# A change to a kernel

A Trainium2 kernel in Tile. Each change is traced through the code before it is run; then its result is given, and at the end why.

## The inputs

From the reference program:

~~~python
D_MODEL = 1024
BATCH = 1
SEQ = 256
DEPTH = 1
MIX_WIDTH = D_MODEL
FNET_WIDTH = MIX_WIDTH // 2
FNET_GROUPS = 4
FNET_GROUP_DIM = FNET_WIDTH // FNET_GROUPS
HEAD_DIM = 64
N_Q_HEADS = (MIX_WIDTH - FNET_WIDTH) // HEAD_DIM
N_KV_HEADS = 2
GQA_GROUP = N_Q_HEADS // N_KV_HEADS
ATTN_WIDTH = N_Q_HEADS * HEAD_DIM
KV_WIDTH = N_KV_HEADS * HEAD_DIM
IN_WIDTH = FNET_WIDTH + ATTN_WIDTH + 2 * KV_WIDTH
D_FF = 2752
GRID_W = 64
AXIS_DIM = HEAD_DIM // 2
ROPE_THETA = 10000.0
Q_BLOCK = 128
EPS = 1e-6
DEPTH_2 = 2
N_A = DEPTH_2 // 2
N_B = DEPTH_2 - N_A
CONV_W = 3
N_HEADS = 8
HEAD_DIM_2 = D_MODEL // N_HEADS
BLOCK = 256
TOPK = 3
Q_CHUNK = 32
ROT_DIM = HEAD_DIM_2 // 4
ROPE_THETA_2 = 500000.0
MEM_LEN = 256
MEM_HEADS = 4
MEM_HEAD_DIM = D_MODEL // MEM_HEADS
D_FF_2 = ((8 * D_MODEL + 3 * 256 - 1) // (3 * 256)) * 256
_drawn_inputs = setup_inputs
def setup_inputs(seed=0):
    out = dict(first_inputs(seed))
    for name, value in second_inputs(seed + 1).items():
        if name != "x":
            out[name + "_2"] = value
    return out
def setup_inputs(seed=0):
    import zlib
    import numpy as np
    out = dict(_drawn_inputs(seed))
    spreads = {}
    factors = {'fnet_b': 2.73,
     'q_norm': 8.0,
     'k_norm': 8.0,
     'norm_mem_2': 8.0,
     'norm_memkv_2': 8.0,
     'norm_ffn_2': 3.566,
     'norm_final_2': 2.799,
     'kv_norm_2': 8.0}
    for name, (base, spread) in spreads.items():
        noise = np.random.default_rng([zlib.crc32(name.encode()), seed]).standard_normal(out[name].shape)
        drawn = base * np.exp(spread * noise) if base else spread * noise
        out[name] = __import__('jax').numpy.asarray(drawn.astype(out[name].dtype))
    for name, factor in factors.items():
        out[name] = (out[name] * factor).astype(out[name].dtype)
    return out
~~~

## The kernel

This version passes the check below. Parts that the changes do not touch are left out, as marked.

~~~python
import fractions
import math
from contextlib import ExitStack
import numpy as np
import concourse.bass as bass
import concourse.tile as tile
from concourse import mybir
F32 = mybir.dt.float32
F32R = mybir.dt.float32r
BF16 = mybir.dt.bfloat16
I32 = mybir.dt.int32
AF = mybir.ActivationFunctionType
ALU = mybir.AluOpType
AX = mybir.AxisListType
PSUM = bass.MemoryType.PSUM
P = 128
T = 256
D = 1024
KB = D // P
EPS = 1e-6
NEG = -3.0e38
MM, AT, FB = 4, 3, 1
TB, WR, WS = 6, 6, 4
WARM, WARM_AFTER = 32, 200
HOLD = 0.5
TCK = dict()
# ... lines 27 to 32 left out
INS = [
# ... lines 34 to 39 left out
def shape_constants():
# ... lines 41 to 49 left out
    inv = inv.astype(np.float32)
    rows = np.repeat(np.arange(4, dtype=np.float32), 64)
    cols = np.tile(np.arange(64, dtype=np.float32), 4)
    ang = np.stack([rows[:, None] * inv[None, :], cols[:, None] * inv[None, :]], 1).astype(np.float64)
    cs, sn = np.cos(ang), np.sin(ang)
    tab = np.stack([np.stack([cs, cs], 2), np.stack([sn, -sn], 2)], 1)
    c["rope1"] = tab.reshape(256, 128).astype(np.float32)
    c["invf"] = np.array([float.fromhex(v) for v in INV_FREQ_2], np.float32).reshape(1, 16)
    k = np.arange(128)
    c["causal"] = np.where(k[None, :] <= k[:, None], 0.0, NEG).astype(np.float32)
    c["ident"] = np.eye(128, dtype=np.float32)
    return c
ENGINES = ("sync", "tensor", "vector", "scalar", "gpsimd")
DMA_NS_PER_BYTE = 1.0 / 360.0
TABLES = {AF.Silu: 1, AF.Exp: 2, AF.Sin: 3}
class Buf:
    def __init__(self, plan, pool, shape, dt, tag, bufs, psum):
        self.plan, self.pool, self.shape, self.dt, self.tag, self.bufs, self.psum = plan, pool, shape, dt, tag, bufs, psum
        self.key = tag
        self.parts = shape[1] if not psum and len(shape) > 2 and shape[1] <= 4 else 1
        self.writer = [None] * self.parts
        self.readers = [[] for _ in range(self.parts)]
        self.tile = None
        self.ops = 0
        self.turn = None
        self.slot = self.first = None
    def view(self):
        return View(self, self.plan.proto(self.shape, self.dt), (), None)
    def place(self):
        if self.tile is None:
            tag = f"{self.tag}_{self.slot}"
            self.tile = self.pool.tile(list(self.shape), self.dt, name=self.plan.name(tag), tag=tag, bufs=1)
        return self.tile
class View:
    def __init__(self, buf, ap, chain, part):
        self.buf, self.ap, self.chain, self.part = buf, ap, chain, part
        self.shape, self.dtype = ap.shape, ap.dtype
    def _then(self, name, *a, **k):
        part = self.part
        if name == "__getitem__" and not self.chain and self.buf.parts > 1 and isinstance(a[0], tuple) and len(a[0]) > 1:
            part = a[0][1]
        return View(self.buf, getattr(self.ap, name)(*a, **k), self.chain + ((name, a, k),), part)
    def __getitem__(self, i):
        return self._then("__getitem__", i)
    def rearrange(self, p, **k):
        return self._then("rearrange", p, **k)
    def to_broadcast(self, s):
        return self._then("to_broadcast", s)
    def bitcast(self, dt):
        return self._then("bitcast", dt)
    def parts(self):
        r = range(self.buf.parts)
        if self.part is None:
            return r
        return (self.part,) if isinstance(self.part, int) else r[self.part]
    def real(self):
        ap = self.buf.place()
        for name, a, k in self.chain:
            ap = getattr(ap, name)(*a, **k)
        return ap
class Op:
    __slots__ = ("i", "eng", "method", "args", "kw", "preds", "succs", "wait", "ready", "dur", "done", "allocs", "bufs", "prio",
                 "table", "nbytes", "start")
def free_size(v):
    n = 1
    for x in v.shape[1:]:
        n *= x
    return n
class Engine:
    def __init__(self, plan, name):
        self.plan, self.name = plan, name
    def __getattr__(self, method):
        def call(*args, **kw):
            self.plan.record(self.name, method, args, kw)
        return call
class Plan:
    def __init__(self, nc):
        import concourse.bacc as bacc
        self.real = nc
        self.scratch = bacc.Bacc("TRN2", target_bir_lowering=False, num_devices=1)
        self.protos = {}
        self.ops = []
        self.n = 0
        self.offset = 0
        self.queues = {}
        for e in ENGINES:
            setattr(self, e, Engine(self, e))
    def name(self, s):
        self.n += 1
        return f"{s}_{self.n}"
    def proto(self, shape, dt):
        k = (tuple(shape), str(dt))
        if k not in self.protos:
            self.protos[k] = self.scratch.dram_tensor(f"proto{len(self.protos)}", tuple(shape), dt, kind="ExternalInput").ap()
        return self.protos[k]
    def tile(self, pool, shape, dt, tag, bufs, psum=False):
        return Buf(self, pool, tuple(shape), dt, tag, bufs, psum).view()
    def cost(self, op, outs, ins):
        o = outs[0] if outs else None
        e, m = op.eng, op.method
        if m == "dma_start":
            return {"sync": 565, "scalar": 667, "gpsimd": 1050}[e]
        n = free_size(o)
        psum = any(v.buf.psum for v in ins)
        if e == "tensor":
            if m == "transpose":
                return 109
            rate = 4.0 if ins[1].dtype == F32 else 4.0 if ins[1].dtype == F32R and n < 256 else 1.0
            return max(rate * n / 2.4, 107 if rate > 1 else 0) + 2.3
        if e == "scalar":
            t = (51 if psum else 93) + n / 1.2
            for k in ("scale", "bias", "accum_out"):
                t += 93 if isinstance(op.kw.get(k), View) else 0
            return t
        if e == "gpsimd":
            return 300 + 165 * n if n <= 32 else 200 + 2 * n
        if m == "tensor_reduce":
            n = free_size(ins[0])
        fast = m in ("tensor_copy", "tensor_scalar") and not psum
        t = 68 + n / (1.92 if fast else 0.96)
        if m in ("tensor_scalar", "scalar_tensor_tensor") and len(ins) > (1 if m == "tensor_scalar" else 2):
            t += 62
        return t + (8 * n if m == "reciprocal" else 0)
    def record(self, eng, method, args, kw):
        op = Op()
        op.i, op.eng, op.method, op.args, op.kw = len(self.ops), eng, method, args, kw
        vs = [a for a in list(args) + list(kw.values()) if isinstance(a, View)]
        first = args[0]
        outs = [first] if isinstance(first, View) else []
        if isinstance(kw.get("accum_out"), View):
            outs.append(kw["accum_out"])
        ins = [v for v in vs if not any(v is o for o in outs)]
        op.preds, op.succs, op.allocs = {}, [], []
        op.prio = op.i + self.offset
        op.table = TABLES.get(args[2], 0) if method == "activation" else 0
        op.nbytes = 0
        if method == "dma_start":
            v = (outs or ins)[0]
            op.nbytes = v.shape[0] * free_size(v) * 4
        op.dur = self.cost(op, outs, ins)
        def after(p):
            if p is not None and p is not op:
                op.preds[p.i] = p
        for v in ins:
            for k in v.parts():
                after(v.buf.writer[k])
                v.buf.readers[k].append(op)
        for v in outs:
            b = v.buf
# ... lines 199 to 204 left out
            for k in v.parts():
                after(b.writer[k])
                for p in b.readers[k]:
                    after(p)
                b.writer[k], b.readers[k] = op, []
        op.bufs = {id(v.buf): v.buf for v in vs}
        for b in op.bufs.values():
            b.ops += 1
        self.ops.append(op)
    def latency(self, a, b):
        if a.method == "dma_start":
            return 0
        if a.eng == b.eng:
            return 0 if a.eng == "tensor" else 130
        if b.eng == "tensor":
            return 250
        return {"tensor": 197, "vector": 130, "scalar": 148, "gpsimd": 75}.get(a.eng, 100)
    def schedule(self):
        import heapq
        ops = self.ops
        for op in ops:
            op.wait, op.ready = len(op.preds), 0.0
            for p in op.preds.values():
                p.succs.append(op)
        free = {k: list(range(q[0])) for k, q in self.queues.items()}
        turn = {k: 0 for k in self.queues}
        pending = {e: [] for e in ENGINES}
        avail = {e: [] for e in ENGINES}
        until = {e: 0.0 for e in ENGINES}
        events = [0.0]
        frees = []
        dma_free, table = 0.0, 0
        left = {}
        last = {}
        for op in ops:
            if not op.wait:
                heapq.heappush(pending[op.eng], (0.0, op.prio, op.i))
        count = 0
        order = []
        parked = {}
        early = {k: set() for k in self.queues}
        def open_for(b):
            return len(free[b.key]) > b.turn - turn[b.key] - sum(t < b.turn for t in early[b.key])
        def unpark(key):
            for x in parked.pop(key, ()):
                heapq.heappush(avail[x.eng], (x.prio, x.i))
        while events:
            now = heapq.heappop(events)
            while events and events[0] <= now:
                heapq.heappop(events)
            while frees and frees[0][0] <= now:
                b = heapq.heappop(frees)[-1]
                free[b.key].append(b.slot)
                unpark(b.key)
            moved = True
            while moved:
                moved = False
                for e in ENGINES:
                    if until[e] > now:
                        continue
                    p, a = pending[e], avail[e]
                    while p and p[0][0] <= now:
                        _, pr, i = heapq.heappop(p)
                        heapq.heappush(a, (pr, i))
                    op = None
                    while a:
                        op = ops[heapq.heappop(a)[1]]
                        for b in op.bufs.values():
                            if b.slot is None and (b.first is not op or not open_for(b)):
                                parked.setdefault(b.key, []).append(op)
                                op = None
                                break
                        if op is not None:
                            break
                    if op is None:
                        continue
                    if op.dur > 500 and e in ("vector", "scalar"):
                        soon = [r for r, pr, _ in p if pr < op.prio and r < now + HOLD * op.dur]
                        if soon:
                            heapq.heappush(a, (op.prio, op.i))
                            heapq.heappush(events, min(soon))
                            continue
                    moved = True
                    for b in op.allocs:
                        b.slot = free[b.key].pop(0)
                        early[b.key].add(b.turn)
                        while turn[b.key] in early[b.key]:
                            early[b.key].remove(turn[b.key])
                            turn[b.key] += 1
                        unpark(b.key)
                    dur = op.dur
                    if op.table and op.table != table:
                        dur += 1283
                        table = op.table
                    op.start = now
                    until[e] = now + dur
                    op.done = now + dur
                    if op.nbytes:
                        dma_free = max(dma_free, now + 1150) + op.nbytes * DMA_NS_PER_BYTE
                        op.done = dma_free + 900
                    heapq.heappush(events, until[e])
                    order.append(op)
                    count += 1
                    for b in op.bufs.values():
                        k = id(b)
                        left[k] = left.get(k, b.ops) - 1
                        last[k] = max(last.get(k, 0.0), op.done)
                        if not left[k]:
                            heapq.heappush(frees, (last[k] + 150, count, b.turn, b.tag, b))
                            heapq.heappush(events, last[k] + 150)
                    for s in op.succs:
                        s.wait -= 1
                        s.ready = max(s.ready, op.done + self.latency(op, s))
                        if not s.wait:
                            heapq.heappush(pending[s.eng], (s.ready, s.prio, s.i))
                            heapq.heappush(events, s.ready)
        assert count == len(ops), (count, len(ops))
        self.time = max(op.done for op in order)
        return order
    def issue(self, order):
        real = lambda a: a.real() if isinstance(a, View) else a
        for op in order:
            f = getattr(getattr(self.real, op.eng), op.method)
            f(*[real(a) for a in op.args], **{k: real(v) for k, v in op.kw.items()})
class Norm:
    def __init__(self, X, r, rb, post=()):
        self.X, self.r, self.rb, self.post = X, r, rb, list(post)
def halves(pairs):
    return [(h[:, i], l[:, i]) for h, l in pairs for i in range(2)]
class Net:
    def __init__(self, ctx, tc, d, c, out, dbg=None, upto=99):
        self.tc, self.nc, self.d, self.c, self.out, self.dbg = tc, Plan(tc.nc), d, c, out, dbg or {}
        self.upto = upto
        pool = lambda name, **k: ctx.enter_context(tc.tile_pool(name=name, bufs=1, **k))
        self.cst = pool("cst")
        self.xp = pool("xp")
        self.hp = pool("hp")
        self.wp = pool("wp")
        self.tp = pool("tp")
        self.kp = pool("kp")
        self.ps = pool("ps", space=PSUM)
        self.first, self.lows, self.filled = [], [], {}
    def new(self, pool, shape, dt, tag, bufs=1, psum=False):
        return self.nc.tile(pool, shape, dt, tag, bufs, psum)
    def const(self, shape, tag, dt=F32):
        return self.new(self.cst, shape, dt, tag)
    def bank(self, tag, bufs):
        return self.new(self.ps, [P, 2, T], F32, tag, bufs, True)
    def mm(self):
        return self.bank("mm", MM)
    def at(self):
        return self.bank("at", AT)
    def h(self, shape=(P, 2, T), dt=F32):
        return self.new(self.hp, shape, dt, "h", 23)
    def t(self, shape=(P, 2, T), dt=F32):
        return self.new(self.tp, shape, dt, "t", TB)
    def s(self, shape, dt=F32):
        tag, bufs = ("s8", 24) if int(np.prod(shape[1:])) <= 8 else ("s32", 8)
        return self.new(self.tp, shape, dt, tag, bufs)
    def copy(self, o, i, scale=None):
        if scale is None:
            self.nc.scalar.activation(o, i, AF.Copy)
        else:
            self.nc.scalar.activation(o, i, AF.Copy, scale=scale)
    def tt(self, o, a, b, op):
        self.nc.vector.tensor_tensor(o, a, b, op)
    def stt(self, o, a, s, b, op0, op1):
        self.nc.vector.scalar_tensor_tensor(o, a, s, b, op0=op0, op1=op1)
    def split(self, src, shape=(P, 2, T)):
        hi, lo = self.h(shape, F32R), self.h(shape, F32R)
        self.copy(hi, src)
        self.tt(lo, src, hi.bitcast(F32), ALU.subtract)
        return hi, lo
    def mm3(self, o, wh, wl, xh, xl, start, stop):
        mm = self.nc.tensor.matmul
        mm(o, wh, xh, start=start, stop=False, skip_group_check=True)
        mm(o, wl, xh, start=False, stop=False, skip_group_check=True)
        mm(o, wh, xl, start=False, stop=stop, skip_group_check=True)
    def row2(self, rb):
        return rb[:, None, :].to_broadcast([P, 2, T])
    def turn(self, o, i):
        self.nc.tensor.transpose(o, i, self.ident)
    def piece(self, k, *parts):
        return self.parted(*(self.first.pop(0) if self.first else self.load(k, *parts)))
    def low(self, f):
        n = len(self.nc.ops)
        r = f()
        self.lows += self.nc.ops[n:]
        return r
    def end_low(self):
        for op in self.lows:
            op.prio += len(self.nc.ops) - self.low_from
        self.lows = []
    def fill(self, form, src, c0, X, tag):
        nc = self.nc
        pieces = []
        for k0, m in self.chunks(KB):
            pieces.append((k0, m) + self.parted(*self.load(m, (src[k0 * P:(k0 + m) * P], c0, T)), tags=("fh", "fl"), bufs=2))
        def products():
            ps = self.new(self.ps, [P, 2, T], F32, "fb", FB, True)
            n = 0
            for k0, m, wh, wl in pieces:
                for i in range(2):
                    c = slice(i * P, (i + 1) * P)
                    for k in range(m):
                        xh, xl = X[k0 + k]
                        n += 1
                        if form == "b":
                            self.mm3(ps[:, i], wh[:, k, c], wl[:, k, c], xh, xl, n == 1, n == 2 * KB)
                        else:
                            self.mm3(ps[:, i], xh[:, c], xl[:, c], wh[:, k], wl[:, k], n == 1, n == 2 * KB)
            hi, lo = (self.new(self.kp, [P, 2, T], F32R, tag + a) for a in "hl")
            self.copy(hi, ps)
            self.tt(lo, ps, hi.bitcast(F32), ALU.subtract)
            return hi, lo
        return self.low(products)
# ... lines 421 to 433 left out
    def parted(self, raw, full, rest, at, tags=("wh", "wl"), bufs=None):
        hi, lo = (self.new(self.wp, [P, 4, T], F32R, t, bufs or WS) for t in tags)
        regions = [(slice(None), slice(0, full))] + ([(slice(0, rest), full)] if rest else [])
        for p, b in regions:
            self.copy(hi[p, b, :at], raw[p, b, :at])
        for p, b in regions:
            self.tt(lo[p, b, :at], raw[p, b, :at], hi[p, b, :at].bitcast(F32), ALU.subtract)
        return hi, lo
    def chunks(self, nk):
        for k0 in range(0, nk, 4):
            yield k0, min(4, nk - k0)
    def form_b(self, parts, X, offs=(0, 128), chunks=None):
        ps = self.mm()
        nk, n = len(X), 0
        if not isinstance(parts, list):
            parts = [parts]
        for k0, m in chunks or self.chunks(nk):
            wh, wl = self.piece(m, *[(src[k0 * P:min((k0 + m) * P, src.shape[0])], c0, nc) for src, c0, nc in parts])
            for i, o in enumerate(offs):
                for k in range(m):
                    xh, xl = X[k0 + k]
                    p = slice(0, xh.shape[0])
                    n += 1
                    self.mm3(ps[:, i], wh[p, k, o:o + P], wl[p, k, o:o + P], xh, xl, n == 1, n == len(offs) * nk)
        return ps
    def form_a(self, src, c0, X):
        ps = self.mm()
        n = 0
        for k0, m in self.chunks(KB):
            wh, wl = self.piece(m, (src[k0 * P:(k0 + m) * P], c0, T))
            for t in range(2):
                for k in range(m):
                    xh, xl = (a[:, t * P:(t + 1) * P] for a in X[k0 + k])
                    n += 1
                    self.mm3(ps[:, t], xh, xl, wh[:, k], wl[:, k], n == 1, n == 2 * KB)
        return ps
# ... lines 470 to 483 left out
    def square(self, o, src, q, gain):
        if gain is None:
            self.nc.scalar.activation(o, src, AF.Square)
        else:
            for i in range(2):
                self.nc.scalar.activation(o[:, i], src[:, i], AF.Square, scale=gain[:, 2 * q + i:2 * q + i + 1])
    def stat(self, st, q, src, gain=None):
        if q == 0:
            acc = self.new(self.tp, [P, 2, T], F32, "acc", 3)
            self.square(acc, src, q, gain)
            return acc
        o = self.t()
        self.square(o, src, q, gain)
        self.tt(st, st, o, ALU.add)
        if q == 3:
            self.tt(st[:, 0], st[:, 0], st[:, 1], ALU.add)
        return st
    def meansq(self, st):
        ps = self.at()
        for t in range(2):
            self.nc.tensor.matmul(ps[:, 0, t:t + 1], st[:, 0, t * P:(t + 1) * P], self.rdim, start=t == 0, stop=t == 1,
                                  skip_group_check=True)
        return ps[:, 0, :2]
    def pow_m05(self, o, i, n):
        self.nc.gpsimd.tensor_tensor(o, i, self.mhalf[:, :n], ALU.pow)
    def rstd(self, v):
        e = self.s([P, 2])
        self.nc.vector.tensor_scalar(e, v, EPS, None, op0=ALU.add)
        r = self.new(self.tp, [P, 2], F32, "r", 6)
        self.pow_m05(r, e, 2)
        return r
    def bcast(self, r):
        ps = self.at()
        for t in range(2):
            self.turn(ps[:, 0, t * P:(t + 1) * P], r[:, t:t + 1].to_broadcast([P, P]))
        rb = self.new(self.tp, [P, T], F32, "rb", 4)
        self.copy(rb, ps[:, 0])
        return rb
    def warm(self):
        z = self.new(self.tp, [P, P], BF16, "z16")
        self.nc.vector.memset(z, 0.0)
        ps = self.mm()
        for _ in range(WARM):
            self.nc.tensor.matmul(ps[:, 0, :P], z, z, start=True, stop=True, skip_group_check=True)
            self.nc.ops[-1].prio += WARM_AFTER
            self.nc.ops[-1].dur = 107
    def setup(self):
        nc, d, c = self.nc, self.d, self.c
        cst = self.cst
        self.warm()
        self.ident = self.const([P, P], "ident")
        nc.scalar.dma_start(self.ident, c["ident"])
        xr = []
        for q in range(4):
            raw = self.h()
            xr.append(raw)
            nc.sync.dma_start(raw, d["x"][0, :, q * T:(q + 1) * T].rearrange("(t p) c -> p t c", p=P))
            if q == 0:
                g0 = self.const([8, P], "g0")
                nc.scalar.dma_start(g0, d["ffn1_norm"].rearrange("(a b) -> a b", b=P))
            if q in (0, 1):
                self.first.append(self.load(2, (d["ffn1_w_gate"][2 * q * P:2 * (q + 1) * P], 0, T)))
        self.rdim = self.const([P, 1], "rdim", F32)
        nc.vector.memset(self.rdim, 1.0 / D)
        self.mhalf = self.const([P, 32], "mhalf", F32)
        nc.vector.memset(self.mhalf, -0.5)
        nc.scalar.activation(self.new(self.tp, [P, 1], F32, "warm"), self.mhalf[:, :1], AF.Silu)
        ps = self.at()
        nc.tensor.transpose(ps[:, 0, :8], g0, self.ident[:8, :8])
        self.g_ffn1 = self.const([P, 8], "g_ffn1", F32)
        nc.vector.tensor_copy(self.g_ffn1, ps[:, 0, :8])
        X, self.xps = [], []
        for q in range(4):
            ps = self.at()
            for i in range(2):
                for t in range(2):
                    self.turn(ps[:, i, t * P:(t + 1) * P], xr[q][:, t, i * P:(i + 1) * P])
            X.append(self.xg(q, ps, self.g_ffn1))
            self.xps.append(ps)
        self.cur = Norm(halves(X), None, None)
        lst = ["mix_norm", "ffn2_norm", "final_norm", "norm_mix_2", "norm_mem_2", "norm_memkv_2", "norm_ffn_2",
               "norm_final_2", "kv_norm_2", "conv_w_2", "fnet_b"]
        sz = {n: int(np.prod(d[n].shape)) // P for n in lst}
        self.gcol = {}
        groups, used = [[], []], [0, 0]
        for n in lst:
            g = 0 if used[0] + sz[n] <= P else 1
            groups[g].append((n, used[g]))
            used[g] += sz[n]
        self.gcols = []
        for g in range(2):
            col = self.const([P, used[g]], f"gcol{g}", F32)
            self.gcols.append((col, groups[g]))
            for n, o in groups[g]:
                self.gcol[n] = col[:, o:o + sz[n]]
    def setup_rest(self):
# ... lines 580 to 605 left out
        self.tt(self.g_joint, self.gcol["final_norm"], self.gcol["norm_mix_2"][:, 0:8], ALU.mult)
    def out_proj(self, src, X, scale, nxt):
        for q in range(4):
            ps = self.form_b((src, q * T, T), X)
            x = self.x[q]
            if scale is None:
                self.tt(x, ps, x, ALU.add)
            else:
                tmp = self.t()
                self.tt(tmp, ps, self.row2(scale), ALU.mult)
                self.tt(x, x, tmp, ALU.add)
            nxt.feed(q)
        self.cur = nxt.finish()
    def ffn(self, gate, up, down, F, nxt, half, first=False):
        n = self.cur
        H = []
        whole = F // T * T
        def act(ps):
            g = self.t()
            self.tt(g, ps, self.row2(n.rb), ALU.mult)
            s = self.t()
            self.nc.scalar.activation(s, g, AF.Silu)
            return s
# ... lines 629 to 661 left out
        def __init__(self, net, gains):
            self.net, self.gains = net, gains
            self.X = [[] for _ in gains]
            self.st = None
        def feed(self, q):
            net = self.net
            for i, g in enumerate(self.gains):
                self.X[i].append(net.xg(q, net.x[q], g, "h" if i else "x"))
            self.st = net.stat(self.st, q, net.x[q])
        def finish(self):
            net = self.net
            r = net.rstd(net.meansq(self.st))
            rb = net.bcast(r)
            ns = [Norm(halves(X), r, rb) for X in self.X]
            return ns[0] if len(ns) == 1 else ns
    class JointNext(Next):
        def __init__(self, net):
            super().__init__(net, [net.g_joint])
            self.st2 = None
        def feed(self, q):
            super().feed(q)
            self.st2 = self.net.stat(self.st2, q, self.net.x[q], self.net.gcol["final_norm"])
# ... lines 684 to 695 left out
            def post(q):
                if not rb1:
                    rb1.append(net.bcast(r1))
                x = net.x[q]
                for i in range(2):
                    net.stt(x[:, i], x[:, i], net.gcol["final_norm"][:, 2 * q + i:2 * q + i + 1], rb1[0], ALU.mult, ALU.mult)
            return Norm(halves(self.X[0]), r, rb, [lambda q=q: post(q) for q in range(4)])
    def final_ffn_out(self, src, X, r):
# ... lines 704 to 718 left out
        def update(q, t, ps):
            x = xt[t][q // 2][:, q % 2]
            self.stt(x, ps, r[:, t:t + 1], x, ALU.mult, ALU.add)
            junk = self.t((P, T))
            nc.scalar.activation(junk, x, AF.Square, accum_out=part[t][:, q:q + 1])
            self.tt(y[t][q // 2][:, q % 2], x, gb[:, q], ALU.mult)
# ... lines 725 to 739 left out
        for q in range(4):
# ... lines 741 to 744 left out
            def run(t, k0, m, wh, wl):
                for k in range(m):
                    xh, xl = (a[:, t * P:(t + 1) * P] for a in X[k0 + k])
                    n[t] += 1
                    self.mm3(ps[t], xh, xl, wh[:, k], wl[:, k], n[t] == 1 and (own or t == 0), n[t] == nk and (own or t == 1))
            tail = []
            for k0, m in self.chunks(nk):
                wh, wl = self.piece(m, (src[k0 * P:(k0 + m) * P], q * T, T))
                run(0, k0, m, wh, wl)
                if own and nk - k0 <= 4 * WS - 2:
                    tail.append((k0, m, wh, wl))
                else:
# ... lines 757 to 764 left out
    def softmax_T(self, sc, scale, causal=False):
# ... lines 766 to 768 left out
        if causal:
            for t in range(2):
                nc.vector.tensor_reduce(mx[:, t:t + 1], sc[:, t, :nk[t]], AX.X, ALU.max)
        else:
            nc.vector.tensor_reduce(mx, sc, AX.X, ALU.max)
        nb = self.s([P, 2])
        if isinstance(scale, float):
            nc.vector.tensor_scalar(nb, mx, -scale, None, op0=ALU.mult)
            scs = [scale, scale]
        else:
            self.stt(nb, mx, -1.0, scale, ALU.mult, ALU.mult)
            scs = [scale[:, 0:1], scale[:, 1:2]]
        sm = self.s([P, 2])
        p = self.h()
        for t in range(2):
            nc.scalar.activation(p[:, t, :nk[t]], sc[:, t, :nk[t]], AF.Exp, bias=nb[:, t:t + 1], scale=scs[t],
                                 accum_out=sm[:, t:t + 1])
        rs = self.s([P, 2])
        nc.vector.reciprocal(rs, sm)
        for t in range(2):
            nc.vector.tensor_scalar(p[:, t, :nk[t]], p[:, t, :nk[t]], rs[:, t:t + 1], None, op0=ALU.mult)
        pt = self.at()
        for kt in range(2):
            for t in range(2):
                if kt * P < nk[t]:
                    self.turn(pt[:, kt, t * P:(t + 1) * P], p[:, t, kt * P:(kt + 1) * P])
        if not causal:
            return self.split(pt)
        o = self.h()
# ... lines 798 to 800 left out
    def mixer(self, nxt):
        nc, d, c, cst = self.nc, self.d, self.c, self.cst
        n = self.cur
        X = n.X
        mm = nc.tensor.matmul
        a = self.t((P, T))
        nc.gpsimd.dma_start(a, c["dft_c"])
# ... lines 808 to 816 left out
        rp = self.t((P, 2, 2, 64))
        nc.gpsimd.dma_start(rp, c["rope1"].rearrange("(t p) (a b) -> p t a b", p=P, a=2))
        tabs = []
        for nme in ("q_norm", "k_norm"):
            g = self.t((P, 64))
            nc.gpsimd.dma_start(g, bass.AP(tensor=d[nme].tensor, offset=d[nme].offset, ap=[[0, P], [1, 64]]))
            o = self.const([P, 2, 2, 64], "rope_" + nme, F32)
            self.tt(o.rearrange("p t a b -> p (t a) b"), rp.rearrange("p t a b -> p (t a) b"),
                    g[:, None, :].to_broadcast([P, 4, 64]), ALU.mult)
            tabs.append(o)
        bias = self.gcol["fnet_b"]
        M = [None] * 4
        self.low_from = len(nc.ops)
        wkv = d["mem_w_kv_2"][0]
        fk = self.fill("b", wkv, 0, self.XM[0], "fk")
        def fnet(q, ps):
            gh, gl = self.split(ps)
            st = []
            for g in range(2):
                o = self.mm()
                hi, lo = self.h(dt=F32R), self.h(dt=F32R)
                for t in range(2):
                    tk = slice(t * P, (t + 1) * P)
                    self.mm3(o[:, t], gh[:, g, tk], gl[:, g, tk], dcs[0], dcs[1], t == 0, t == 1)
                for t in range(2):
                    self.copy(hi[:, t], o[:, t], n.r[:, t:t + 1])
                    self.stt(lo[:, t], o[:, t], n.r[:, t:t + 1], hi[:, t].bitcast(F32), ALU.mult, ALU.subtract)
                st.append((hi, lo))
            o = self.mm()
            k = 0
            for g in range(2):
                for t in range(2):
                    for i in range(2):
                        k += 1
                        sl = slice(i * P, (i + 1) * P)
                        self.mm3(o[:, g], st[g][0][:, t, sl], st[g][1][:, t, sl], dss[t][0][:, i], dss[t][1][:, i],
                                 k == 1, k == 8)
            mh, ml = self.split(o)
            o = self.mm()
            hi, lo = self.h(dt=F32R), self.h(dt=F32R)
            for g in range(2):
                self.mm3(o[:, g], fw[0][:, 2 * q + g], fw[1][:, 2 * q + g], mh[:, g], ml[:, g], g == 0, g == 1)
            for g in range(2):
                b = bias[:, 2 * q + g:2 * q + g + 1]
                nc.scalar.activation(hi[:, g], o[:, g], AF.Identity, bias=b)
                self.stt(lo[:, g], o[:, g], b, hi[:, g].bitcast(F32), ALU.add, ALU.subtract)
            M[q] = (hi, lo)
# ... lines 864 to 877 left out
        def rope(raw, nh, tab):
            v = raw.rearrange("p t (a b) -> p t a b", b=64)
            t1, t2 = self.h((P, 2, nh * 64)), self.t((P, 2, nh * 64))
            for i, o in enumerate((t1, t2)):
                self.tt(o.rearrange("p t (a b) -> p t a b", b=64), v,
                        tab[:, :, i][:, :, None, :].to_broadcast([P, 2, nh, 64]), ALU.mult)
            f = lambda a, i: a.rearrange("p t (a h c) -> p (t a) h c", h=2, c=16)[:, :, i]
            for i in range(2):
                self.tt(f(t1, i), f(t1, i), f(t2, 1 - i), ALU.add)
            return t1
        kv = self.form_a(d["w_in"], 1024, X)
        V = []
# ... lines 890 to 912 left out
        def qheads(c0):
            raw, rr = heads(self.form_a(d["w_in"], c0, X), 4)
            rq = self.new(self.tp, [P, 4, 2], F32, "rq", 2)
            nc.vector.tensor_scalar(rq, rr.rearrange("p (t a) -> p a t", t=2), 0.125, None, op0=ALU.mult)
            qr = rope(raw, 4, tabs[0])
            hl = []
            for t in range(2):
                a = self.h((P, 4, 2, 64), F32R)
                v = qr[:, t].rearrange("p (a b) -> p a b", b=64)
                self.copy(a[:, :, 0], v)
                self.tt(a[:, :, 1], v, a[:, :, 0].bitcast(F32), ALU.subtract)
                hl.append(a)
            qT = []
            for i in range(2):
                ps = self.at()
                for b in range(2):
                    for t in range(2):
                        self.turn(ps[:, b, t * P:(t + 1) * P],
                                  hl[t][:, 2 * i + b].rearrange("p a b -> p (a b)").bitcast(F32))
                o = self.h(dt=F32R)
                self.copy(o, ps)
                qT.append(o)
            return qT, rq
        def attend(e, qT, rq):
            o = self.mm()
            for i in range(2):
                for b in range(2):
                    ps = self.at()
                    for t in range(2):
                        for k in range(2):
                            mm(ps[:, t], qT[i][:, b, t * P:(t + 1) * P], kT[k][:, e], start=t == 0 and k == 0,
                               stop=t == 1 and k == 1, skip_group_check=True)
                    ph, pl = self.softmax_T(ps, rq[:, 2 * i + b, :])
                    c = slice(64 - b * 64, 192 - b * 64)
                    for kt in range(2):
                        self.mm3(o[:, i], V[e][0][:, kt, c], V[e][1][:, kt, c], ph[:, kt], pl[:, kt],
                                 i == 0 and b == 0 and kt == 0, i == 1 and b == 1 and kt == 1)
            M[2 + e] = self.split(o)
        attend(0, *qheads(512))
        self.filled[0, 0] = fk + self.low(lambda: self.fill("a", wkv, D, self.XM[0], "fv"))
        qb = qheads(768)
        f0 = self.form_b((d["w_in"], 0, T), X)
        attend(1, *qb)
        fnet(0, f0)
        fnet(1, self.form_b((d["w_in"], T, T), X))
        self.end_low()
        self.out_proj(d["w_out"], halves(M), None, nxt)
    def conv(self, nxt):
        nc, d = self.nc, self.d
        n = self.cur
        rb2 = self.new(self.tp, [P, T], F32, "rb", 4)
        self.tt(rb2, n.rb, n.rb, ALU.mult)
        w = d["conv_w_in_2"][0]
        taps = self.gcol["conv_w_2"]
        Y = []
        for q in range(4):
# ... lines 969 to 977 left out
            for i in range(2):
                j = 2 * q + i
                nc.scalar.activation(g[:, i], z[:, i, 2:], AF.Copy, scale=taps[:, 16 + j:17 + j])
                self.stt(g[:, i], z[:, i, 1:T + 1], taps[:, 8 + j:9 + j], g[:, i], ALU.mult, ALU.add)
                self.stt(g[:, i], z[:, i, 0:T], taps[:, j:j + 1], g[:, i], ALU.mult, ALU.add)
# ... lines 983 to 1007 left out
        self.XM = {}
        self.mem_parts(0)
    def mem_parts(self, l):
        g = self.gcol["norm_memkv_2"][:, l * 8:l * 8 + 8]
        self.XM[l] = halves([self.xg(q, self.memT[q], g, "m") for q in range(4)])
    def mem_attn(self, l, nxt):
        nc, d = self.nc, self.d
        n = self.cur
        wkv = d["mem_w_kv_2"][l]
        if l not in self.XM:
            self.mem_parts(l)
        XM = self.XM[l]
        sc = self.new(self.tp, [P, 2], F32, "r", 6)
        nc.vector.tensor_scalar(sc, n.r, 1.0 / 16, None, op0=ALU.mult)
        O = []
        for h in range(4):
            if (l, h) in self.filled:
                kh, kl, vh, vl = self.filled[l, h]
            else:
                kh, kl = self.split(self.form_b((wkv, h * T, T), XM))
                vh, vl = self.split(self.form_a(wkv, D + h * T, XM))
            qh, ql = self.split(self.form_b((d["mem_w_q_2"][l], h * T, T), n.X))
            ps = self.at()
            for t in range(2):
                tk = slice(t * P, (t + 1) * P)
                for i in range(2):
                    self.mm3(ps[:, t], qh[:, i, tk], ql[:, i, tk], kh[:, i], kl[:, i], t == 0 and i == 0, t == 1 and i == 1)
            ph, pl = self.softmax_T(ps, sc)
            o = self.mm()
            for i in range(2):
                sl = slice(i * P, (i + 1) * P)
                for kt in range(2):
                    self.mm3(o[:, i], vh[:, kt, sl], vl[:, kt, sl], ph[:, kt], pl[:, kt], i == 0 and kt == 0, i == 1 and kt == 1)
            O.append(self.split(o))
        self.out_proj(d["mem_w_o_2"][l], halves(O), None, nxt)
    def rope_tables(self):
        nc, d, c, cst = self.nc, self.d, self.c, self.cst
        pi = self.const([P, 2], "pos_i", I32)
        nc.gpsimd.dma_start(pi, d["positions_2"].rearrange("o (t p) -> p (o t)", p=P))
        pf = self.const([P, 2], "pos_f", F32)
        nc.vector.tensor_copy(pf, pi)
        iv = self.const([P, 16], "invf", F32)
        nc.gpsimd.dma_start(iv, bass.AP(tensor=c["invf"].tensor, offset=c["invf"].offset, ap=[[0, P], [1, 16]]))
        a = self.const([P, 2, 16], "ang", F32)
        for t in range(2):
            nc.vector.tensor_scalar(a[:, t], iv, pf[:, t:t + 1], None, op0=ALU.mult)
        two_pi = 2 * fractions.Fraction(31415926535897932384626433832795028841971693993751, 10 ** 49)
        parts = []
        for _ in range(6):
            e = fractions.Fraction(2) ** (math.floor(math.log2(float(two_pi))) - 11)
            q = math.floor(two_pi / e) * e
            parts.append(float(q))
            two_pi -= q
        shp = [P, 2, 16]
        magic = 1.5 * 2.0 ** 23
        for _ in range(2):
            q = self.s(shp)
            nc.vector.tensor_scalar(q, a, 1.0 / (2.0 * math.pi), magic, op0=ALU.mult, op1=ALU.add)
            k = self.s(shp)
            nc.vector.tensor_scalar(k, q, magic, None, op0=ALU.subtract)
            kh = self.s(shp, F32R)
            nc.vector.tensor_copy(kh, k)
            kl = self.s(shp)
            self.tt(kl, k, kh.bitcast(F32), ALU.subtract)
            for pt in parts:
                for kk in (kh.bitcast(F32), kl):
                    b = self.s(shp)
                    self.stt(b, kk, -pt, a, ALU.mult, ALU.add)
                    a = b
        lim = 3.1415925
        r = self.s(shp)
        nc.vector.tensor_scalar(r, a, lim, -lim, op0=ALU.min, op1=ALU.max)
        m = self.s(shp)
        self.stt(m, r, -1.0, r, ALU.mult, ALU.min)
        m2 = self.s(shp)
        nc.vector.tensor_scalar(m2, m, math.pi / 2, None, op0=ALU.add)
        self.sin2 = self.const(shp, "sin2", F32)
        self.cos2 = self.const(shp, "cos2", F32)
        nc.scalar.activation(self.sin2, r, AF.Sin)
        nc.scalar.activation(self.cos2, m2, AF.Sin)
        cm = self.t((P, P))
        nc.gpsimd.dma_start(cm, c["causal"])
        self.cmask = self.const([P, P], "cmask", BF16)
        nc.vector.tensor_copy(self.cmask, cm)
        self.identb = self.const([P, P], "identb", BF16)
        nc.vector.tensor_copy(self.identb, self.ident)
    def moba(self, nxt):
        nc, d = self.nc, self.d
        mm = nc.tensor.matmul
        nkv, nq = self.cur
        r = nq.r
        def turned(w, c0, X):
            ps = self.form_a(w, c0, X)
            a = self.h()
            for t in range(2):
                self.copy(a[:, t], ps[:, t], r[:, t:t + 1])
            v = a.rearrange("p t (a b) -> p t a b", a=2)[:, :, :, :32].rearrange("p t a (h c) -> p t a h c", h=2)
            tc_, ts_ = self.t((P, 2, 2, 2, 16)), self.t((P, 2, 2, 2, 16))
            for x in range(2):
                tab = lambda b: b[:, :, None, :].to_broadcast([P, 2, 2, 16])
                self.tt(tc_[:, :, :, x], v[:, :, :, x], tab(self.cos2), ALU.mult)
                self.tt(ts_[:, :, :, x], v[:, :, :, x], tab(self.sin2), ALU.mult)
            self.tt(v[:, :, :, 0], tc_[:, :, :, 0], ts_[:, :, :, 1], ALU.subtract)
            self.tt(v[:, :, :, 1], tc_[:, :, :, 1], ts_[:, :, :, 0], ALU.add)
            ps = self.at()
            for i in range(2):
                for t in range(2):
                    self.turn(ps[:, i, t * P:(t + 1) * P], a[:, t, i * P:(i + 1) * P])
            o = self.h()
            self.copy(o, ps)
            return o
        O = []
        def attend(qT, kT, V):
            o = self.mm()
            for i in range(2):
                ps = self.at()
                mm(ps[:, 0, :P], qT[:, i, :P], kT[:, i, :P], start=True, stop=False, skip_group_check=True)
                mm(ps[:, 0, :P], self.identb, self.cmask, start=False, stop=True, skip_group_check=True)
                mm(ps[:, 1], qT[:, i, P:], kT[:, i], start=True, stop=False, skip_group_check=True)
                mm(ps[:, 1, P:], self.identb, self.cmask, start=False, stop=True, skip_group_check=True)
                pT = self.softmax_T(ps, 1.0 / math.sqrt(128), causal=True)
                sl = slice(i * P, (i + 1) * P)
                mm(o[:, i], V[:, 0, sl], pT[:, 0], start=True, stop=False, skip_group_check=True)
                mm(o[:, i, P:], V[:, 1, sl], pT[:, 1, P:], start=False, stop=True, skip_group_check=True)
            O.append(self.split(o))
        for c0 in range(0, D, 256):
            k = turned(d["w_kv_2"], c0, nkv.X)
            ps = self.form_a(d["w_kv_2"], D + c0, nkv.X)
            V = self.h()
# ... lines 1137 to 1140 left out
    def dump(self, name):
        if name in self.dbg:
            for q in range(4):
                self.nc.gpsimd.dma_start(self.dbg[name][q * T:(q + 1) * T].rearrange("(i p) t -> p i t", p=P), self.x[q])
    def build(self):
# ... lines 1146 to 1148 left out
        N = lambda *gs: Net.Next(self, list(gs))
        l = lambda n, i: g[n][:, i * 8:(i + 1) * 8]
        FF = 2816
        gu = d["ffn_w_gu_2"]
        def s0():
            self.ffn(d["ffn1_w_gate"], d["ffn1_w_up"], d["ffn1_w_down"], 2752, N(g["mix_norm"]), True, first=True)
        def s1():
            self.mixer(N(g["ffn2_norm"]))
        def s2():
            self.ffn(d["ffn2_w_gate"], d["ffn2_w_up"], d["ffn2_w_down"], 2752, Net.JointNext(self), True)
        def s3():
            self.rope_tables()
            self.conv(N(l("norm_mem_2", 0)))
        def s4():
            self.mem_attn(0, N(l("norm_ffn_2", 0)))
        def s5():
            self.ffn(gu[0][:, :FF], gu[0][:, FF:], d["ffn_w_down_2"][0], FF,
                     N(g["kv_norm_2"], l("norm_mix_2", 1)), False)
        def s6():
            self.moba(N(l("norm_mem_2", 1)))
        def s7():
            self.mem_attn(1, N(l("norm_ffn_2", 1)))
        def s8():
            self.ffn(gu[1][:, :FF], gu[1][:, FF:], d["ffn_w_down_2"][1], FF, None, False)
# ... lines 1173 to 1180 left out
def kernel(**inputs):
# ... lines 1182 to 1185 left out
    def dram(name, a):
        arrays[name] = a
        return nc.dram_tensor(name, a.shape, mybir.dt.from_np(a.dtype), kind="ExternalInput").ap()
    d = {n: dram(f"in_{n}_dram", np.ascontiguousarray(inputs[n])) for n in INS}
    c = {n: dram(f"const_{n}_dram", a) for n, a in shape_constants().items()}
    out = nc.dram_tensor("out_0_dram", (1, T, D), F32, kind="ExternalOutput").ap()
# ... lines 1192 to 1197 left out
~~~

## The check

Each version is built for the chip and then run in the instruction-level simulator with its race detector on. The run must end, and the outputs must be finite and agree with the reference within bounds. A version can fail by a data race, a semaphore race, a deadlock, NaN or inf, wrong values, a read of memory that it has not written, or a refusal by the build. The simulator fills memory that was never written with NaN and refuses most reads of bytes that still belong to an earlier tile. Tile gives a tile its slot at its first write; tiles of one tag take their slots in the order in which the code first writes them, while other ready work may be reordered; a deadlock over slots is found when the kernel is built. The race detector takes semaphore waits and drains, with what follows from them, as order. Queue order serves between TensorE's matmuls and transposes, except in the row-tile case below; on another engine it does not order a compute instruction's write after an earlier compute instruction's read, whatever the distance. It also counts as data races, when nothing orders them, two engines on one PSUM bank and 32-partition quadrant, reads included; two matmuls from different row tiles of one tiling mode into one bank and quadrant; and two Pool instructions in which different Q7 cores both read or both write the same 16 partitions, the cores being counted from each operand's start partition. A wait on an engine's compute instruction covers its earlier compute instructions. Most reads of SBUF or PSUM bytes last written under another tensor's name are refused, padding included.

## Change 1, to the kernel above

~~~diff
--- before.py
+++ after.py
@@ -60,6 +60,7 @@
     c["ident"] = np.eye(128, dtype=np.float32)
     return c
 ENGINES = ("sync", "tensor", "vector", "scalar", "gpsimd")
+CLOCK_TICK, CLOCK_COLUMNS = 10240 / 3, 3060
 DMA_NS_PER_BYTE = 1.0 / 360.0
 TABLES = {AF.Silu: 1, AF.Exp: 2, AF.Sin: 3}
 class Buf:
@@ -109,7 +110,7 @@
         return ap
 class Op:
     __slots__ = ("i", "eng", "method", "args", "kw", "preds", "succs", "wait", "ready", "dur", "done", "allocs", "bufs", "prio",
-                 "table", "nbytes", "start")
+                 "table", "nbytes", "start", "rows")
 def free_size(v):
     n = 1
     for x in v.shape[1:]:
@@ -183,6 +184,7 @@
         op.prio = op.i + self.offset
         op.table = TABLES.get(args[2], 0) if method == "activation" else 0
         op.nbytes = 0
+        op.rows = args[1].shape[0] if eng == "tensor" else 0
         if method == "dma_start":
             v = (outs or ins)[0]
             op.nbytes = v.shape[0] * free_size(v) * 4
@@ -234,6 +236,7 @@
         events = [0.0]
         frees = []
         dma_free, table = 0.0, 0
+        clock = [-1, 0.0, False]
         left = {}
         last = {}
         for op in ops:
@@ -293,6 +296,13 @@
                             turn[b.key] += 1
                         unpark(b.key)
                     dur = op.dur
+                    if e == "tensor":
+                        tick = int(now // CLOCK_TICK)
+                        if tick != clock[0]:
+                            clock = [tick, 0.0, tick == clock[0] + 1 and clock[1] >= CLOCK_COLUMNS]
+                        clock[1] += 2.4 * (dur - 2.3) * op.rows / P
+                        if not clock[2]:
+                            dur = 2 * (dur - 2.3)
                     if op.table and op.table != table:
                         dur += 1283
                         table = op.table
@@ -380,6 +390,8 @@
         mm(o, wh, xh, start=start, stop=False, skip_group_check=True)
         mm(o, wl, xh, start=False, stop=False, skip_group_check=True)
         mm(o, wh, xl, start=False, stop=stop, skip_group_check=True)
+    def tables(self, func, after):
+        self.nc.scalar.activation(self.s([P, 1]), after, func, scale=0.0)
     def row2(self, rb):
         return rb[:, None, :].to_broadcast([P, 2, T])
     def turn(self, o, i):
@@ -526,7 +538,6 @@
         for _ in range(WARM):
             self.nc.tensor.matmul(ps[:, 0, :P], z, z, start=True, stop=True, skip_group_check=True)
             self.nc.ops[-1].prio += WARM_AFTER
-            self.nc.ops[-1].dur = 107
     def setup(self):
         nc, d, c = self.nc, self.d, self.c
         cst = self.cst
@@ -778,7 +789,7 @@
         else:
             self.stt(nb, mx, -1.0, scale, ALU.mult, ALU.mult)
             scs = [scale[:, 0:1], scale[:, 1:2]]
-        sm = self.s([P, 2])
+        sm = self.sm = self.s([P, 2])
         p = self.h()
         for t in range(2):
             nc.scalar.activation(p[:, t, :nk[t]], sc[:, t, :nk[t]], AF.Exp, bias=nb[:, t:t + 1], scale=scs[t],
@@ -826,6 +837,7 @@
             tabs.append(o)
         bias = self.gcol["fnet_b"]
         M = [None] * 4
+        self.tables(AF.Exp, X[0][0][:, :1].bitcast(F32))
         self.low_from = len(nc.ops)
         wkv = d["mem_w_kv_2"][0]
         fk = self.fill("b", wkv, 0, self.XM[0], "fk")
@@ -953,6 +965,7 @@
         qb = qheads(768)
         f0 = self.form_b((d["w_in"], 0, T), X)
         attend(1, *qb)
+        self.tables(AF.Silu, self.sm[:, :1])
         fnet(0, f0)
         fnet(1, self.form_b((d["w_in"], T, T), X))
         self.end_low()
@@ -1017,6 +1030,7 @@
         if l not in self.XM:
             self.mem_parts(l)
         XM = self.XM[l]
+        self.tables(AF.Exp, n.X[0][0][:, :1].bitcast(F32))
         sc = self.new(self.tp, [P, 2], F32, "r", 6)
         nc.vector.tensor_scalar(sc, n.r, 1.0 / 16, None, op0=ALU.mult)
         O = []
@@ -1039,6 +1053,7 @@
                 for kt in range(2):
                     self.mm3(o[:, i], vh[:, kt, sl], vl[:, kt, sl], ph[:, kt], pl[:, kt], i == 0 and kt == 0, i == 1 and kt == 1)
             O.append(self.split(o))
+        self.tables(AF.Silu, self.sm[:, :1])
         self.out_proj(d["mem_w_o_2"][l], halves(O), None, nxt)
     def rope_tables(self):
         nc, d, c, cst = self.nc, self.d, self.c, self.cst
@@ -1096,6 +1111,7 @@
         mm = nc.tensor.matmul
         nkv, nq = self.cur
         r = nq.r
+        self.tables(AF.Exp, nq.X[0][0][:, :1].bitcast(F32))
         def turned(w, c0, X):
             ps = self.form_a(w, c0, X)
             a = self.h()
~~~

### Trace

1. The diff in order:
   - `CLOCK_TICK, CLOCK_COLUMNS` are two host constants.
   - `Op.__slots__` gains `rows`, and `record` sets `op.rows` from `args[1].shape[0]` for tensor ops.
   - `schedule` gains the `clock` list and changes `dur` of tensor ops.
   - `Net.tables` adds one ScalarE activation into a fresh `[P, 1]` tile of tag `s8`.
   - `warm` loses `dur = 107`.
   - `softmax_T` keeps its `sm` as `self.sm`.
   - `tables` is called five times: at the head of `mixer`, `mem_attn` and `moba` with `AF.Exp` on an X column, and after the attention of `mixer` and `mem_attn` with `AF.Silu` on `self.sm[:, :1]`.

2. `rows`. Does every tensor op have a second positional argument with a shape? The printed calls include `mm(o, wh, xh, ...)`, `matmul(ps[:, 0, t:t + 1], st[...], self.rdim, ...)`, `transpose(o, i, self.ident)` and `matmul(ps[:, 0, :P], z, z, ...)`. In `bcast` the second is `r[:, t:t + 1].to_broadcast([P, P])`, a View with shape (128, 128). For `g0` it is 8. `rows` is in the slots, so the assignment is legal; other engines get 0 without touching `args[1]`.

3. The clock arithmetic. On the first tensor op at `now` near 0, `tick` is 0 and `clock[0]` is -1, so the list becomes `[0, 0.0, False]`: the adjacency holds, but 0.0 >= 3060 does not. A bf16 warm matmul has n = 128, so `op.dur` is 53.3 + 2.3 = 55.6. It adds 128 columns and costs 2 × 53.3 = 106.7 ns, close to the removed 107. About 32 of them fit in one tick of 3413 ns and sum to about 4096, above 3060, so the following tick may be warm. An idle tick makes `tick` jump by more than one and the flag goes False. Can `dur` become zero or negative? The smallest printed case is n = 1 with F32: `max(1.67, 107) + 2.3` gives 107 after the subtraction. A transpose gives 106.7. An F32R matmul of 256 columns gives 106.7. All are positive, so `until["tensor"]` advances and the loop makes progress.

4. The clock changes the issue order. Can another order break a dependency? An op enters `pending` only when `s.wait` reaches 0, that is, after all its `preds` were appended to `order`. A slot returns to `free` only when `left[k]` reaches 0, after every op on that buffer was appended. So `order` respects data order, and each new holder of `tag_slot` comes after all accessors of the previous holder. The tile layer then derives semaphores from the actual accesses, whatever durations the plan assumed. A wrong estimate costs time only.

5. Could the plan stall, so that `assert count == len(ops)` fires? `open_for` demands more free slots than unallocated earlier turns of the tag, so earlier turns keep their slots. The new `s8` tile has one op, its own first write. On being chosen it takes the slot, `left` drops from 1 to 0, and the slot comes back 150 ns after `done`. While it waits for its input it reserves one of 24 slots. For `mixer` the input is `X[0][0]`, written by the previous stage, upon which nothing later in the stage acts, so the reservation ends. Partly left-out lines of `record` set `turn`, `first` and `allocs`; they apply per buffer, and this buffer has an ordinary first writer.

6. The Exp inputs. Who writes `X[0][0][:, :1]`? `halves` yields `h[:, i]`, and X[0][0] is the high half of block 0, shape (128, 256). The `[:, :1]` comes on a non-empty chain, so `_then` keeps `part` = 0 and `record` adds the writer of part 0 as a predecessor. The matmuls of the stage consume the same tile later, so the X column is not released early. `bitcast(F32)` changes no element size; the same form is used on `hi`. In `moba`, `nkv, nq = self.cur` are two Norms, and `nq.X` is a list of pairs, so `nq.X[0][0]` indexes correctly. The writer `xg` is left out; its pairs feed `mm3` directly.

7. The Silu inputs. Is `self.sm` bound and fully written? In `mixer`, `attend(0)` and `attend(1)` both ran `softmax_T` in record order before the call, and in `mem_attn` four heads did. `sm` is `[P, 2]`, written by `accum_out=sm[:, t:t + 1]` for t = 0 and 1. The buffer has `parts` 1, so its last writer is the t = 1 Exp. The added reader raises `b.ops` before `schedule` runs, so the `sm` slot stays held until that read; recycling it underneath is ruled out. Its extended life depends on `sm` alone, so no cycle arises with `reciprocal` or `out_proj`.

8. Legality and values. The activation reads SBUF, writes SBUF fp32 at [128, 1], with an immediate scale 0.0. The Trainium skill's ScalarE page gives `func(scale * in + bias)`, so finite inputs give Exp(0) = 1 and Silu(0) = 0. The result is never read. Could the inputs be inf, making 0 × inf NaN? X and softmax sums feed outputs that must already be finite, and `sm` is a positive sum of exponentials of max-shifted scores. No neighbour takes the dummy tile's bytes except through a later `s8` holder, which writes its own tile first.

9. Neighbours on ScalarE. An inserted Exp ahead of a Silu can only cause additional table loads. The skill says a missing table yields garbage without a fault, but that a compiler pass places a load before each activation that needs one; `TABLES` here is only a cost model. PSUM stays at 4 + 3 + 1 banks, with no new PSUM operand.

10. Weighing. Nothing followed to a failure. The riskiest new access is the late read of `self.sm[:, :1]`, closed by `b.ops += 1` together with the `left[k]` count, which keep the slot until that read. What remains is a changed interleaving passing through partly unseen lines. The forecast is a pass.

Verdict before the run: it passes the check (chance of passing: 91 in 100).

### Result

The version passed the check.

## Why change 1 passed

A near version produced NaN or inf:

~~~text
NonfiniteError: dt.float32@xh0_0_1915_11924_set:[[512, 128], [1, 1]]_acted has 29 nonfinite elements, 22.65625%
~~~

From that version to this one:

~~~diff
--- before.py
+++ after.py
@@ -392,5 +392,5 @@
         mm(o, wh, xl, start=False, stop=stop, skip_group_check=True)
     def tables(self, func, after):
-        self.nc.scalar.activation(self.s([P, 1]), after, func)
+        self.nc.scalar.activation(self.s([P, 1]), after, func, scale=0.0)
     def row2(self, rb):
         return rb[:, None, :].to_broadcast([P, 2, T])
~~~

The riskiest new lines are the five `tables` calls: ScalarE activations, three on X columns and two on softmax sums, whose results nothing reads, but which the simulator still checks.

The near version's message reports 29 nonfinite of 128 values, 22.65625%, for an access with 128 rows at step 512 and one column. That fits one column of a `[P, 2, T]` tile, as in `n.X[0][0][:, :1].bitcast(F32)`. The two versions differ only in `scale=0.0`. Without it, `AF.Exp` is taken of the X value itself. X is not yet normalised: `n.r` is applied later, and in `mem_attn` the gain `norm_mem_2` is multiplied up by 8.0. Exp then overflows fp32 in 29 partitions: the same X is finite, since the passing version multiplies it by 0.0 and gets no NaN. The message does not say which call; the name `xh0` fits the "x" tag of `mixer` or `mem_attn`, while `moba` passes the second Norm, fed with tag "h".

The Trainium skill's ScalarE page supplies the deciding rule: ACTIVATE computes `func(scale * in + bias)`. With scale 0.0 and finite input the argument is 0, so Exp gives 1 and Silu 0.

The tile order stays sound. `record` makes each call depend on its input's writer, and `b.ops += 1` keeps the `sm` slot until the late Silu read. The clock alters the plan's durations and, through them, the order in which ready ops are issued, but no dependency.

The trace in hindsight. The forecast was right. Step 8 decided it: it applied `func(scale * in + bias)` with the immediate 0.0 and asked whether an inf input could give NaN. It did not spell out that Exp of unscaled X overflows, which the near run shows. The doubts of steps 5 and 6, over the left-out lines of `record` that set `turn`, `first` and `allocs` and over the left-out `xg`, are settled for the simulator by the pass. Step 9's table loads rest on the skill page; their effect on a chip is not run.

To carry over. When a dummy activation is added to bring in a table early, check that its function stays finite on the values it really reads, even if nothing reads the result. Here a zero scale makes the argument 0 for any finite input.
